# A change to a kernel

A Trainium2 kernel in raw Bass. Each change is traced through the code before it is run; then its result is given, and at the end why.

## The inputs

From the reference program:

~~~python
D_MODEL = 1024
BATCH = 1
SEQ = 512
DEPTH = 2
N_MEM = 256
BLOCK_Q = 128
MIX_WIDTH = D_MODEL
MEM_WIDTH = D_MODEL // 4
MAIN_WIDTH = MIX_WIDTH - MEM_WIDTH
MEM_HEADS = 4
MEM_DIM = MEM_WIDTH // MEM_HEADS
MLA_V = 64
MLA_HEADS = MAIN_WIDTH // MLA_V
MLA_NOPE = 64
MLA_ROPE = 32
MLA_QK = MLA_NOPE + MLA_ROPE
Q_LORA = 384
KV_LORA = 256
ROPE_THETA = 10000.0
MAX_POS_OFFSET = 4096
FOX_DIM = 64
FOX_HEADS = MAIN_WIDTH // FOX_DIM
EPS = 1e-6
N_A = (DEPTH + 1) // 2
N_B = DEPTH // 2
A_IN = Q_LORA + KV_LORA + MLA_ROPE + MEM_WIDTH + MIX_WIDTH
B_IN = 3 * MAIN_WIDTH + FOX_HEADS + MEM_WIDTH + MIX_WIDTH
DEPTH_2 = 1
CHUNK = 64
SSD_HEADS = 16
SSD_HEAD_DIM = 64
SSD_INNER = SSD_HEADS * SSD_HEAD_DIM
SSD_GROUPS = 2
SSD_STATE = 128
SSD_CONV = 4
SSD_SCAN_CHUNK = CHUNK
CONV_DIM = SSD_INNER + 2 * SSD_GROUPS * SSD_STATE
SB_HEADS = 16
SB_HEAD_DIM = 64
SB_INNER = SB_HEADS * SB_HEAD_DIM
SB_BLOCK = 128
N_BRANCH = 2
IN_COLS = sum(IN_SIZES)
_drawn_inputs = setup_inputs
def setup_inputs(seed=0):
    out = dict(first_inputs(seed))
    for name, value in second_inputs(seed + 1).items():
        if name != "x":
            out[name + "_2"] = value
    return out
def setup_inputs(seed=0):
    import zlib
    import numpy as np
    out = dict(_drawn_inputs(seed))
    spreads = {}
    factors = {'norm_post': 4.422,
     'mem_norm': 7.424,
     'q_norm_a': 6.038,
     'kv_norm_a': 3.917,
     'b_gate_2': 46.847,
     'conv_b_2': 17.932,
     'd_skip_2': 139.691,
     'norm_pre_2': 4.692,
     'dt_bias_2': 2.819,
     'a_log_2': 3.979,
     'ssd_norm_2': 23.935,
     'norm_post_2': 7.132}
    for name, (base, spread) in spreads.items():
        noise = np.random.default_rng([zlib.crc32(name.encode()), seed]).standard_normal(out[name].shape)
        drawn = base * np.exp(spread * noise) if base else spread * noise
        out[name] = __import__('jax').numpy.asarray(drawn.astype(out[name].dtype))
    for name, factor in factors.items():
        out[name] = (out[name] * factor).astype(out[name].dtype)
    return out
~~~

## The kernel

This version passes the check below. Parts that the changes do not touch are left out, as marked.

~~~python
from contextlib import ExitStack
import numpy as np
import concourse.bass as bass
from concourse import mybir
P = 128
F32 = mybir.dt.float32
I32 = mybir.dt.int32
BF16 = mybir.dt.bfloat16
F32R = mybir.dt.float32r
ALU = mybir.AluOpType
ACT = mybir.ActivationFunctionType
AX = mybir.AxisListType
ds = bass.ds
D = 1024
T = 512
MB = T // P
# ... lines 17 to 19 left out
MEM_W, MAIN_W = D // 4, D - D // 4
HD = 64
MEM_H, A_H, B_H = MEM_W // HD, MAIN_W // HD, MAIN_W // HD
NOPE, ROPE = 64, 32
QK_A = NOPE + ROPE
HALF = ROPE // 2
Q_LORA, KV_LORA = 384, 256
# ... lines 27 to 30 left out
C_H, C_G, C_N, TAPS = 16, 2, 128, 4
# ... lines 32 to 39 left out
PIECE = 1024
RAW = 4
class Count:
    def __init__(self, sem):
        self.sem, self.total = sem, 0
# ... lines 45 to 50 left out
        self.sem, self.base = sem, base
    def __call__(self, n):
        return self.sem, n + self.base
class Projection:
# ... lines 55 to 59 left out
        self.width = width
        self.pieces = pieces
        self.piece0 = piece0
        self.before = before
        self.turn = (2 if loop else n) * len(pieces)
        self.product = product
# ... lines 66 to 72 left out
        self.evac = evac
        self.heads = heads
        self.by_block = by_block
        self.parts = parts
    def done_after(self, k, q, g):
        if self.by_block == q // len(self.pieces):
            return self.before + self.groups * len(self.pieces) * self.by_block + \
                len(self.pieces) * g + q % len(self.pieces) + 1
        return self.before + self.groups * q + g + 1 + self.groups * self.turn * k
# ... lines 82 to 95 left out
        self.parts = parts
# ... lines 97 to 113 left out
        self.add = add
# ... lines 115 to 129 left out
        self.steps = [(p, b) for p, X in enumerate(pairs) for b in ((3, 0, 2, 1) if X.causal else (0, 1, 2, 3))]
# ... lines 131 to 147 left out
def turns(eng, n, emit, after=(None, None)):
# ... lines 149 to 158 left out
def build(nc, i, out):
    ctx = ExitStack()
    with ctx:
# ... lines 162 to 170 left out
        w_raw = [sb(f"w_raw{n}", [P, PIECE]) for n in range(RAW)]
# ... lines 172 to 229 left out
        AV = MAIN_W // 2
# ... lines 231 to 294 left out
        w_high, w_rest = count("w_high"), count("w_rest")
# ... lines 296 to 298 left out
        C = {n: count(n) for n in (
            "product", "evac", "sq", "root", "rinv", "scaled", "turned", "high_act", "normed",
            "post_sq", "post_gain", "post_sum", "post_root", "post_out", "post_add",
            "exped",
            "pair_scores", "lowest", "inverse", "weights", "weights_turned", "weights_in", "valued",
            "gated", "gated_hi", "gated_lo")}
# ... lines 305 to 308 left out
        def project(w, c0, width, n, groups, product, dst, func=ACT.Copy, loop=False, evac=True, first=0,
# ... lines 310 to 330 left out
            return Projection(n=n, groups=groups, width=width, pieces=of_chunk, piece0=piece0, before=before,
                              product=product, dst=dst, func=func, loop=loop, w=w, c0=c0, parity=parity,
                              banks_free=banks_free, evac=C["evac"].take(n * groups) if evac else None, heads=heads, by_block=by_block, parts=parts)
        def chunk_turns(eng, S, emit, after=(None, None)):
# ... lines 335 to 345 left out
        def tokens_by(k0=0):
            def product(x, w, kk, g):
# ... lines 348 to 355 left out
        def project_sp(sp, S):
            def emit(k, s):
                for j, (r0, r) in enumerate(S.pieces):
                    q = s * len(S.pieces) + j
                    p = S.piece0 + q
                    if p >= RAW or not isinstance(k, int) or k:
                        sp.wait_ge(w_rest.sem, p - RAW + 1 + S.turn * k)
                    if S.heads:
                        heads_in(sp, S.w, p, r0, r, S.width, s * S.heads[1], *S.heads)
                        continue
                    if S.parts:
                        parts_in(sp, S, p, r0, r)
                        continue
                    src = S.w.rearrange("(k p) n -> p k n", p=P)[:, r0:r0 + r, ds(S.c0 + (2 * k + s) * S.width, S.width)]
                    sp.dma_start(w_raw[p % RAW][:, 0:r * S.width].rearrange("p (k n) -> p k n", k=r),
                                 src).then_inc(w_in[p % RAW].sem, 16)
            chunk_turns(sp, S, emit)
        def heads_in(sp, w, p, r0, r, width, h0, stride, n, c0):
            to = w_raw[p % RAW][:, 0:r * width].rearrange("p (k h c) -> p k h c", k=r, h=n)
            src = w.rearrange("(k p) (h c) -> p k h c", p=P, c=stride)[:, r0:r0 + r, h0:h0 + n, c0:c0 + width // n]
            parts = min(r, n)
            for x in range(parts):
                a, b = (to[:, :, x], src[:, :, x]) if n == parts else (to[:, x], src[:, x])
                sp.dma_start(a, b).then_inc((w_in if x == parts - 1 else w_parts)[p % RAW].sem, 16)
        def parts_in(sp, S, p, r0, r):
            to = w_raw[p % RAW][:, 0:r * S.width].rearrange("p (k n) -> p k n", k=r)
            src, at = S.w.rearrange("(k p) n -> p k n", p=P)[:, r0:r0 + r], 0
            for c0, n in S.parts:
                done = w_in if at + n == S.width else w_parts
                sp.dma_start(to[:, :, at:at + n], src[:, :, c0:c0 + n]).then_inc(done[p % RAW].sem, 16)
# ... lines 386 to 388 left out
        def w_at(p):
            if p in apart:
                size = pieces[p][0] * pieces[p][1]
                return tuple(w_more[:, n:n + size] for n in apart[p])
            return w_hi[p % 2], w_lo[p % 2]
        def piece_size(S, k, q):
            if isinstance(k, int):
                p = S.piece0 + S.turn * k + q
                return pieces[p][0] * pieces[p][1] if p < len(pieces) else 0
            return S.width * S.pieces[q % len(S.pieces)][1]
        def high_part(act, p, size, more=0):
            act.wait_ge(w_in[p % RAW].sem, 16 * (p // RAW + 1) + more)
            if p in more_at:
# ... lines 402 to 407 stand in the diff
                to = slice(0, size // 2)
                nc.gpsimd.tensor_tensor(lo[:, to], w_raw[p % RAW][:, to], hi[:, to].bitcast(F32),
                                        ALU.subtract).then_inc(w_begun.sem, 1)
                to = slice(size // 2, size)
# ... lines 412 to 419 stand in the diff
            size = pieces[p][0] * pieces[p][1]
            dve.wait_ge(w_high.sem, p + 1)
            dve.wait_ge(w_rest.sem, p)
            nc.vector.tensor_tensor(lo[:, 0:size], w_raw[p % RAW][:, 0:size], hi[:, 0:size].bitcast(F32),
                                    ALU.subtract).then_inc(w_rest.sem, 1)
        def split_ahead_act(act, S, k, q):
            size = piece_size(S, k, q + 2)
            if size:
                if S.piece0 + q + 2 in FOUR_HOMES:
                    act.wait_ge(C["product"].sem, S.done_after(k, q - 1, S.groups - 1) if q else S.before)
                else:
                    act.wait_ge(C["product"].sem, S.done_after(k, q, S.groups - 1))
                high_part(act, S.piece0 + q + 2, size, S.turn // RAW * 16 * k if S.loop else 0)
        def project_pool(pool, S, early=None, at=None):
            def emit(k, s):
                for j in range(len(S.pieces)):
# ... lines 436 to 440 left out
                    size = piece_size(S, k, q + 2)
                    if S.piece0 + q + 2 in rest_on_dve:
                        continue
                    if size:
                        if S.piece0 + q + 1 in rest_on_dve:
                            pool.wait_ge(w_rest.sem, S.piece0 + q + 2)
                        pool.wait_ge(w_high.sem, S.piece0 + q + 3 + S.turn * k)
                        rest(S.piece0 + q + 2, size)
            chunk_turns(pool, S, emit)
        def project_pe(pe, S, acts=None, ready=None, between=None, turns_in=(), also=None, after=(None, None), first_order=None, last_bank_free=None, begun=False):
            if S.banks_free > 0:
                pe.wait_ge(C["evac"].sem, S.banks_free)
            def emit(k, s):
# ... lines 454 to 460 left out
                for j, block in each:
# ... lines 462 to 467 left out
                    elif not block:
                        pe.wait_ge(w_rest.sem, p + 1 + S.turn * k)
                    wh, wl = (w[:, 0:r * S.width].rearrange("p (k n) -> p k n", k=r) for w in w_at(p))
# ... lines 471 to 474 left out
                    for g in in_order if block is None else (block,):
                        if last_bank_free and isinstance(k, int) and k == 0 and q == 0 and g == 1:
                            pe.wait_ge(*last_bank_free)
                        if acts and isinstance(k, int) and k == 0 and q == 0:
                            pe.wait_ge(*acts.normed((acts.order.index(g) + 1) * len(acts.parts)))
                        for kk in range(r):
                            if halved and g == in_order[0] and kk == r // 2:
                                pe.wait_ge(w_rest.sem, p + 1)
                            if ready and isinstance(k, int) and k == 0 and s == 0 and g == in_order[0]:
                                pe.wait_ge(*ready(rows_before + kk + 1))
# ... lines 485 to 489 left out
                        mm.then_inc(C["product"].sem, 2 if begun and q < 2 and g == in_order[-1] else 1)
# ... lines 491 to 495 left out
        def project_act(act, S, take=None, first=None, between=None, freed=None, split=0, after=(None, None)):
            def emit(k, s):
                last = len(S.pieces) - 1
# ... lines 499 to 505 left out
                for g in range(S.groups if S.evac else 0):
                    act.wait_ge(C["product"].sem, S.done(k, s, g))
                    if take:
                        take(k, s, g)
                    else:
                        to = S.dst(S, k, s, g)
# ... lines 512 to 521 left out
        def norm_stage(src, blocks, norms, parts, gain, free=None, gain_in=None, rounds=True,
                       order=range(MB), places=range(MB), free_at=0, banks_free=None):
# ... lines 524 to 531 left out
        def wait_free(eng, N, m):
            if N.free and m >= N.free_at:
                eng.wait_ge(C["product"].sem, N.free.done_after(0, N.free.n * len(N.free.pieces) - 1, N.order[m]))
        def round_act(act, N, m):
            wait_free(act, N, m)
            t0 = N.order[m] * P
            for p, (a, c0, n, k0, b0) in enumerate(N.parts):
                act.wait_ge(*N.turned(m * len(N.parts) + p + 1))
# ... lines 540 to 601 left out
        def norm_low(dve, N, m):
            wait_free(dve, N, m)
            t0 = N.order[m] * P
            for p, (a, c0, n, k0, b0) in enumerate(N.parts):
                dve.wait_ge(*N.turned(m * len(N.parts) + p + 1))
                hi, lo = (t[:, k0:k0 + n, t0:t0 + P] for t in (acts_hi, acts_lo))
# ... lines 608 to 615 left out
        def out_act(act, O, S, before, N=None):
            def square(half, m):
                n = MB * half + m
                act.wait_ge(C["product"].sem, S.done(0, half, m))
# ... lines 620 to 636 left out
            def next_piece(n, used=None):
                size = piece_size(S, 0, 8 + n)
                if size:
                    if used:
                        act.wait_ge(C["product"].sem, S.done_after(0, used, MB - 1))
# ... lines 642 to 646 left out
            for q in (2, 3):
                act.wait_ge(C["product"].sem, S.done_after(0, q, MB - 1))
# ... lines 649 to 670 left out
        def post_dve(dve, O, row_ready, N=None):
# ... lines 672 to 676 left out
            for m in range(MB):
                dve.wait_ge(*O.sq(MB + m + 1))
                nc.vector.tensor_tensor(stat[:, 32 + m:33 + m], stat[:, 24 + m:25 + m],
                                        stat[:, 28 + m:29 + m], ALU.add).then_inc(O.sum.sem, 1)
# ... lines 681 to 686 left out
                for of in (slice(0, D),) if N or m < MB - 1 else (slice(0, D // 2), slice(D // 2, D)):
                    nc.vector.scalar_tensor_tensor(h[:, m, of], gate[:, m, of], stat[:, 36 + m:37 + m], h[:, m, of],
                                                   ALU.mult, ALU.add).then_inc(O.add.sem, 1)
# ... lines 690 to 701 left out
        def sweep_pe(pe, A, turn_in, counts, beside=None, lag=1, bank_free=None, begin_next=None, second=()):
            steps = len(A.steps)
# ... lines 704 to 728 left out
            def turn_w(i):
                if not 0 <= i < 2 * steps:
# ... lines 731 to 738 left out
            def values(p):
# ... lines 740 to 743 left out
                if bank_free and p == 0:
                    pe.wait_ge(*bank_free)
# ... lines 746 to 753 left out
            for s in range(steps + 3) if lag == 2 else ():
                score(s)
                turn_w(2 * s - 4)
                turn_w(2 * s - 3)
                if s % 4 == 2:
                    values(s // 4 - 1)
                if beside:
# ... lines 761 to 768 stand in the diff
                turn_in(before)
                if beside:
                    beside(s)
                if s % 4 == 1:
                    values(s // 4 - 1)
                turn_w(2 * s - 2)
                turn_w(2 * s - 1)
                turn_in(after)
        def sweep_act(act, A, between, after, lag=1, copies_first=()):
            steps = len(A.steps)
            def exp(i):
                if i >= 2 * steps:
# ... lines 781 to 790 left out
            def collect_w(i):
                if not 0 <= i < 2 * steps:
# ... lines 793 to 800 left out
            copies_first = (*copies_first, steps - 4, steps - 3, steps - 1)
            for s in range(steps + lag):
                if s in copies_first:
                    collect_w(2 * s - 2 * lag)
                    collect_w(2 * s - 2 * lag + 1)
# ... lines 806 to 812 left out
        def sweep_dve(dve, A, after, lag=1, early=None):
            steps = len(A.steps)
# ... lines 815 to 844 left out
            for s in range(steps):
                if early:
                    early(s)
                if early and s < steps - 2:
# ... lines 849 to 851 left out
                if not early and s < steps - 2:
                    lowest(2 * s + 2)
                share(2 * s + 1)
                if not early and s < steps - 2:
                    lowest(2 * s + 3)
                if s == steps - 2:
                    lowest(2 * s + 2)
                    lowest(2 * s + 3)
                if s % 4 == lag:
                    weigh(s // 4 - 1)
                after(s)
            for c in range(2, len(A.pairs) - 1):
# ... lines 864 to 873 stand in the diff
                                     start=j + kk + t == 0, stop=False)
        def gated_high(act, A, c):
            at = A.pairs[c].slot
            act.wait_ge(*A.gated(c + 1))
            nc.scalar.activation(acts_hi[:, at, :], gateT[:, at, :], ACT.Copy).then_inc(A.high.sem, 1)
        def gated_low(dve, A, c):
            at = A.pairs[c].slot
            dve.wait_ge(*A.high(c + 1))
            dve.wait_ge(*A.gated(c + 1))
            nc.vector.tensor_tensor(acts_lo[:, at, :], gateT[:, at, :], acts_hi[:, at, :].bitcast(F32),
                                    ALU.subtract).then_inc(A.low.sem, 1)
        def by_mem(x, w, kk, g):
            return w[:, g * P:(g + 1) * P], x[:, kk, 0:N_MEM]
        def mem_by(x, w, kk, g):
            return x[:, kk, g * P:(g + 1) * P], w
# ... lines 889 to 899 left out
        def scale_mem(dve):
            for m in range(MEMB):
# ... lines 902 to 907 left out
                for a in range(2):
                    of = slice(512 * a, 512 * a + 512)
# ... lines 910 to 918 left out
        def mem_part(a, m):
            hi, lo = (t[:, 4 * a:4 * a + 4, m * P:(m + 1) * P] for t in (acts_hi, acts_lo))
# ... lines 921 to 934 left out
        pA_v = project(i["w_kv_up_a"][0], 0, A_H // 2 * HD, 2, MB, tokens_by(Q_LORA // P), None,
                       heads=(2 * HD, A_H // 2, HD))
        products[0] -= 2 * MB
        pA_qk = project(i["w_q_up_a"][0], 0, P, A_H, 1, by_tokens, None, evac=False, heads=(QK_A, 2, 0),
# ... lines 939 to 944 left out
        MP = MEM_H // 2
# ... lines 946 to 958 left out
        def copy_rope(pool, p):
            pool.wait_ge(rope_made.sem, p // 2 + 2)
            pool.wait_ge(*attA.scored(4 * (MP + p - 1)))
            pool.wait_ge(w_rest.sem, pA_qk.piece0 + 2 * p + 2)
# ... lines 963 to 969 left out
        def mla_pair(p):
            rope_in = (rope_made.sem, 2) if p == 0 else (rope_act.sem, 2) if p == 1 else (rope_copied.sem, 2 * p - 2)
            second_in = ((qk_second.sem, 2 * p + 2 - BY_BOTH),) if p else ()
            return Pair(MB, True, lambda e: aqT2[e][p % 2], lambda e: akT2[e][p % 2],
                        lambda c, e: a_v[p // 3][:, c, (2 * p % 6 + e) * HD:(2 * p % 6 + e + 1) * HD], p,
                        ((qk_made.sem, 2 * p + 2), rope_in, pA_v.evac(2 * MB)) + second_in)
        attA = sweep_stage([mem_pair(p, 0) for p in range(MP)] + [mla_pair(p) for p in range(A_H // 2)])
# ... lines 977 to 1011 left out
        def lat_high(act, j):
            act.wait_ge(C["product"].sem, pA_gate.done_after(0, 6 + j, 1))
# ... lines 1014 to 1016 left out
        def lat_low(dve):
            for c in range(LATS):
                dve.wait_ge(lat_hi.sem, c + 1)
                nc.vector.tensor_tensor(acts_lo[:, c, :], lat_rows[:, c, :], acts_hi[:, c, :].bitcast(F32),
                                        ALU.subtract).then_inc(lat_lo.sem, 1)
        def rope_columns(k, s, g):
            to = a_qr[:, g, :].rearrange("p (u i j c) -> p u i j c", i=2, j=2, c=ROPE)
            of = bank_of(pA_qr, s, g)[:, 0:A_H * ROPE].rearrange("p (u j i c) -> p u i j c", i=2, j=2, c=ROPE)
            nc.scalar.activation(to[:, :, 0], of[:, :, 1], ACT.Copy)
            nc.scalar.activation(to[:, :, 1], of[:, :, 0], ACT.Copy).then_inc(pA_qr.evac.sem, 1)
        def rotate(eng, link, x1, x2, y1, y2, c, s, t):
            for n, (x, f) in enumerate(((x1, c), (x2, s), (x2, c), (x1, s))):
                ins = eng.tensor_tensor(t[n], x, f, ALU.mult)
            link(ins)
            eng.tensor_tensor(y1, t[0], t[1], ALU.subtract)
            return eng.tensor_tensor(y2, t[2], t[3], ALU.add)
        def rotate_q(pool, link):
            pool.wait_ge(sem["rope_trig"], 1)
            pool.wait_ge(*pA_qr.evac(MB))
            for m in range(MB):
# ... lines 1037 to 1039 left out
                ins = rotate(nc.gpsimd, link, x1, x2, x1, x2, b[0], b[1], rot)
                if m < MB - 1:
                    link(ins)
            ins.then_inc(sem["rope_done"], 1)
        def mla_sp(sp):
            S = pA_qk
            for q in range(S.n):
                p = S.piece0 + q
                sp.wait_ge(w_rest.sem, p - RAW + 1)
                if q % 2:
                    heads_in(sp, i["w_kv_up_a"][0], p, 0, KV_LORA // P, P, q - 1, 2 * HD, 2, 0)
                else:
                    heads_in(sp, i["w_q_up_a"][0], p, 0, Q_LORA // P, P, q, QK_A, 2, 0)
# ... lines 1053 to 1058 stand in the diff
            return a_v[u // MB][:, u % MB, :], bank[v_bank(u)][:, 0:AV]
        def mla_pe(pe):
            S = pA_qk
            done = [0]
            def turn_rope(u):
                if u == 0:
# ... lines 1065 to 1075 left out
            def project_head(q, x):
                p, kk, t = S.piece0 + q, x // 3, x % 3
                last = (QN, KN)[q % 2] - 1
                if x == 0:
                    pe.wait_ge(w_rest.sem, p + 1)
# ... lines 1081 to 1088 left out
                mm = nc.tensor.matmul(bank[0][:, :], w[:, kk * P:(kk + 1) * P],
                                      acts[:, kk + (0, Q_LORA // P)[q % 2], :], start=x == 0, stop=x == last)
                if x == last:
                    mm.then_inc(C["product"].sem, 1)
            def v_unit(u):
                c, g = u // MB, u % MB
                if g == 0:
                    pe.wait_ge(w_rest.sem, pA_v.piece0 + c + 1)
                if u >= 2:
                    pe.wait_ge(*pA_v.evac(u))
                wh, wl = (w[:, 0:2 * AV].rearrange("p (k n) -> p k n", k=2) for w in w_at(pA_v.piece0 + c))
                for x in range(6):
                    kk, t = x // 3, x % 3
                    mm = nc.tensor.matmul(bank[v_bank(u)][:, 0:AV],
                                          (acts_hi, acts_hi, acts_lo)[t][:, Q_LORA // P + kk, g * P:(g + 1) * P],
                                          (wh, wl, wh)[t][:, kk, :], start=x == 0, stop=x == 5)
                mm.then_inc(v_made.sem, 1)
            def beside(s):
                if s in V_STEPS:
                    v_unit(2 + V_STEPS.index(s))
            def turn_in(n):
# ... lines 1110 to 1119 left out
            def counts(s):
                if s < 4:
                    return (5, 4, 3, 3)[s]
                if s < 4 * MP:
                    return 1
                if s < 4 * (MP + A_H // 2 - 1):
                    return (QN, 0, KN, 0)[s % 4]
                return 0
# ... lines 1128 to 1134 stand in the diff
            S = pA_qk
            last = 4 * (MP + A_H // 2 - 1)
            def collect(q):
                p = q // 2
                act.wait_ge(C["product"].sem, S.done_after(0, q, 0))
                if p >= 2:
                    act.wait_ge(*attA.scored(4 * (MP + p - 1)))
                for e in range(2 if q < BY_BOTH else 1):
                    rows = slice(e * HD, (e + 1) * HD)
                    ins = nc.scalar.activation((aqT2, akT2)[q % 2][e][p % 2][rows], bank[0][rows, :], ACT.Copy,
                                               scale=(QK_A ** -0.5, 1.0)[q % 2])
                ins.then_inc(qk_made.sem, 1)
            def rope_keys():
                act.wait_ge(sem["head_turned"], 1)
                for e in range(2):
                    rows = key_rows(e, 1)
                    ins = nc.scalar.activation(akT2[e][1][rows], bank[0][rows, :], ACT.Copy)
                ins.then_inc(rope_act.sem, 1)
            def rope_queries():
                act.wait_ge(sem["head_turned"], 2)
                act.wait_ge(rope_made.sem, 2)
                for e in range(2):
                    rows = rope_rows(e)
                    ins = nc.scalar.activation(aqT2[e][1][rows], bank[0][rows, :], ACT.Copy, scale=QK_A ** -0.5)
                ins.then_inc(rope_act.sem, 1)
            def after(s):
                if s in V_STEPS[4:]:
                    keep_v(2 + V_STEPS.index(s))
                if s < 4 and s % 2:
                    collect(s // 2)
                    split_ahead_act(act, S, 0, s // 2)
                if s == 4:
                    rope_keys()
                if s == 5:
# ... lines 1169 to 1175 stand in the diff
                act.wait_ge(v_made.sem, u + 1)
                nc.scalar.activation(to, of, ACT.Copy).then_inc(pA_v.evac.sem, 1)
            def between(s):
                if 4 * MP < s <= last and s % 2:
                    split_ahead_act(act, S, 0, head_of_step(s - 1))
            keep_v(0)
            keep_v(1)
            sweep_act(act, attA, between, after, lag=2, copies_first=range(4 * MP + 1, last, 2))
            for c in range(4, len(attA.pairs)):
                gated_high(act, attA, c)
        def mla_dve(dve):
            last = 4 * (MP + A_H // 2 - 1)
            def collect_second(q):
                p, rows = q // 2, slice(HD, 2 * HD)
                dve.wait_ge(C["product"].sem, pA_qk.done_after(0, q, 0))
                if p >= 2:
                    dve.wait_ge(*attA.scored(4 * (MP + p - 1)))
                nc.vector.tensor_scalar((aqT2, akT2)[q % 2][1][p % 2][rows], bank[0][rows, :],
                                        (QK_A ** -0.5, 1.0)[q % 2], None, ALU.mult).then_inc(qk_second.sem, 1)
            def early(s):
                if s in V_STEPS[:4]:
                    v = 2 + V_STEPS.index(s)
                    to, of = store_v(v)
                    dve.wait_ge(v_made.sem, v + 1)
                    nc.vector.tensor_copy(to, of).then_inc(pA_v.evac.sem, 1)
                if 4 * MP <= s < last and s % 2 == 0:
                    collect_second(head_of_step(s))
                u = s - 4
                if 0 <= u < RG + 1:
                    dve.wait_ge(sem["head_turned"], u + 1)
                    if u < 2:
                        for e in range(2):
                            rows = rope_rows(e) if u else key_rows(e, 0)
                            ins = nc.vector.tensor_scalar((akT2, aqT2)[u][e][0][rows], bank[0][rows, :],
                                                          QK_A ** -0.5 if u else 1.0, None, ALU.mult)
                    else:
                        ins = nc.vector.tensor_scalar(q_ropeT[u - 1], bank[0][:, :].rearrange("p (m t) -> p m t", m=MB),
# ... lines 1213 to 1225 stand in the diff
        pre.append(norm_stage(h, MB, whole, whole_parts, G_PRE[1], pA_out, (gain_in.sem, 16)))
        wb = i["w_in_b"][0]
        VW = MAIN_W // 2
        pB_v = project(wb, 2 * MAIN_W, VW, 1, MB, tb, to_columns(b_v), by_block=0)
        pB_vf = project(wb, 2 * MAIN_W + VW, VW + B_H, 1, MB, tb, None)
        pB_qm = project(wb, 3 * MAIN_W + B_H, MEM_W, 1, 2, by_tokens, to_rows(q_memT))
        pB_gate = project(wb, 3 * MAIN_W + B_H + MEM_W, 256, 4, 2, by_tokens, to_rows(gateT), ACT.Silu)
# ... lines 1233 to 1243 left out
        attB = sweep_stage([mem_pair(p, 1) for p in range(MP)] + [fox_pair(p) for p in range(B_H // 2)])
# ... lines 1245 to 1253 left out
        def fox_sp(sp):
            S = pB_qk
            for q in range(S.n):
                p = S.piece0 + q
                sp.wait_ge(w_rest.sem, p - RAW + 1)
                c0 = q % 2 * MAIN_W + q // 2 * P
                sp.dma_start(w_raw[p % RAW][:, :].rearrange("p (k n) -> p k n", k=KD),
                             S.w.rearrange("(k p) n -> p k n", p=P)[:, :, c0:c0 + P]).then_inc(w_in[p % RAW].sem, 16)
# ... lines 1262 to 1269 left out
        def fox_pe(pe):
            S = pB_qk
            done = [0]
            def turn_in(n):
                for _ in range(n):
                    q, x = done[0] // 24, done[0] % 24
                    p, kk, t = S.piece0 + q, x // 3, x % 3
                    if x == 0:
                        pe.wait_ge(w_rest.sem, p + 1)
# ... lines 1279 to 1282 left out
                    mm = nc.tensor.matmul(bank[0][:, :], w[:, kk * P:(kk + 1) * P], acts[:, kk, :],
                                          start=x == 0, stop=x == 23)
                    if x == 23:
                        mm.then_inc(C["product"].sem, 1)
                    done[0] += 1
            def counts(s):
                if s < 4 * MP:
                    return (0, 16, 8, 8, 8, 8, 5, 5)[s]
# ... lines 1291 to 1297 stand in the diff
                p = q // 2
                act.wait_ge(C["product"].sem, S.done_after(0, q, 0))
                if p >= 2:
                    act.wait_ge(*attB.scored(4 * (MP + p - 1)))
                nc.scalar.activation((qT2, kT2)[q % 2][p % 2], bank[0][:, :], ACT.Copy,
                                     scale=(HD ** -0.5, 1.0)[q % 2]).then_inc(qk_in.sem, 1)
            ended_at = {2: 0, 5: 1}
            ended_at.update((4 * MP + 2 * n, 2 + n) for n in range(S.n - 2))
            last = 4 * (MP + B_H // 2 - 1)
            def after(s):
# ... lines 1308 to 1310 left out
                if s == last:
                    act.wait_ge(C["product"].sem, S.done_after(0, S.n - 1, 0))
                for c in {1: (0, 1), 2: (2,), 3: (3,)}.get(s - last, ()):
                    gated_high(act, attB, c)
            sweep_act(act, attB, lambda s: None, after, lag=2)
            for c in range(4, len(attB.pairs)):
                gated_high(act, attB, c)
        def fox_dve(dve):
            def after(s):
                if s == 4 * (MP + B_H // 2 - 1):
                    dve.wait_ge(C["product"].sem, pB_qk.done_after(0, pB_qk.n - 1, 0))
                if s == 4 * (MP + B_H // 2 - 1):
                    rest_dve(dve, pB_out.piece0 + 1)
                if s == 4 * (MP + B_H // 2 - 1) + 1:
                    gated_low(dve, attB, 0)
                    gated_low(dve, attB, 1)
            sweep_dve(dve, attB, after, lag=2)
        pB_out = project(i["w_out"][1], 0, 512, 2, MB, tb, None, evac=False, first=3, by_block=1)
        post.append(post_stage())
        pre.append(norm_stage(h, MB, whole, whole_parts, G_PRE[2], pB_out, (gain_in.sem, 32)))
# ... lines 1331 to 1333 left out
        ZW = 256
        pC_zd = project(wc, Z0, ZW + C_H, 1, MB, tb, lambda S, k, s, g: z_left[g][:, 0:ZW], by_block=0,
                        parts=((Z0, ZW), (DT0, C_H)), rows_each=2)
# ... lines 1337 to 1362 left out
        sem = {n: c.sem for n, c in misc.items()}
        def chain(eng, name):
            def link(ins):
                misc[name].total += 1
                ins.then_inc(sem[name], 1)
# ... lines 1368 to 1372 left out
        def ssd_act(act):
# ... lines 1374 to 1409 left out
            for f in range(XT):
# ... lines 1411 to 1413 left out
                to = c_x[:, f // 2, f % 2 * 512:f % 2 * 512 + 512] if f < 2 * MB else \
                    c_B[:, f - 2 * MB].rearrange("p m n -> p (m n)")
                nc.scalar.activation(to, bank[OB + (f + 2) % 4][:, :], ACT.Copy).then_inc(sem["xT_out"], 1)
# ... lines 1417 to 1452 left out
        def beside_pe(pe, slot):
            before = sum(BESIDE[:slot])
            for x in range(before, before + BESIDE[slot]):
                q, g, kk, t = x // 24, x // 6 % 4, x // 3 % 2, x % 3
# ... lines 1457 to 1468 left out
                    mm.then_inc(C["product"].sem, 1)
        def beside_act(act, slot):
            for q in ended(slot):
                c = q // 4
                if q % 4 == 3:
# ... lines 1474 to 1478 left out
                    for g in range(MB):
                        act.wait_ge(C["product"].sem, pC_z.done_after(0, q, g))
                        to = (z_left[g][:, ZW:512], z_right[:, g], s_v[:, g, 0:512], s_v[:, g, 512:1024])[c]
# ... lines 1482 to 1590 left out
        def choose_pool(link):
# ... lines 1592 to 1597 left out
            for a in range(PARTS):
                ins = nc.gpsimd.affine_select(out=chosen[:, C_H:C_H + MB], in_=chosen[:, C_H:C_H + MB],
# ... lines 1600 to 1604 left out
        def ssd_dve(dve, link):
            S = pC_x
            for g in range(MB):
                dve.wait_ge(*pC_zd.evac(g + 1))
                ins = nc.vector.tensor_tensor(c_u[:, g], bank_of(pC_zd, 0, g)[:, ZW:ZW + C_H], dtb_row, ALU.add)
# ... lines 1610 to 1617 left out
            def emit(k, s):
                for g in range(S.groups):
                    n = s * S.groups + g
                    src, to, taps = x_in[n % 2], acc[n % 2], conv_taps(4 * k + n)
# ... lines 1622 to 1626 left out
                    for t in range(1, TAPS):
                        dve.wait_ge(sem["conv_in"], 3 * n + t + 12 * k)
                        ins = nc.vector.scalar_tensor_tensor(to, src[:, t:t + T], taps[t], to, ALU.mult, ALU.add)
                        ins.then_inc(sem["conv_in" if t < TAPS - 1 else "conv_acc"], 1)
            def split_sums():
# ... lines 1632 to 1635 left out
                for a in range(PARTS):
                    if a:
                        link(nc.vector.tensor_tensor(left_over[a], left_over[a - 1], acs_parts[:, :, a - 1], ALU.subtract))
                    ins = nc.vector.tensor_copy(acs_parts[:, :, a], left_over[a])
# ... lines 1640 to 1643 left out
            for m in range(MB):
                dve.wait_ge(sem["xT_out"], 2 * m + 2)
                ins = nc.vector.tensor_tensor(c_xdt[:, m].rearrange("p (h d) -> p h d", d=HD),
# ... lines 1647 to 1737 left out
        def stick_pool(pool):
            S = pC_qk
            def low(q):
                size = piece_size(S, 0, q + 2)
# ... lines 1742 to 1767 left out
        def stick_pe(pe):
            S = pC_qk
            done = [0]
            def turn_in(n):
                for _ in range(n):
                    q, x = done[0] // 24, done[0] % 24
                    p, kk, t = S.piece0 + q, x // 3, x % 3
# ... lines 1775 to 1783 left out
                        mm.then_inc(C["product"].sem, 1)
# ... lines 1785 to 1834 left out
        def stick_act(act):
            S = pC_qk
            def collect(q):
                p = q // 2
                if q >= S.n:
                    act.wait_ge(C["product"].sem, S.done_after(0, q, 0))
# ... lines 1841 to 1843 left out
                act.wait_ge(C["product"].sem, S.done_after(0, q, 0))
# ... lines 1845 to 1887 left out
        def stick_dve(dve):
# ... lines 1889 to 1894 left out
            for n in range(2):
                ins = nc.vector.memset(left[n][:, T:T + 1], 1.0)
            ins.then_inc(sem["scan_one"], 1)
# ... lines 1898 to 1914 left out
        def high_rows(act, S, j, rows, ready, made):
            act.wait_ge(C["product"].sem, S.done_after(0, (S.n - 1) * len(S.pieces) + j, S.groups - 1))
# ... lines 1917 to 1919 left out
        def low_rows(dve, j, rows, made, rest_made):
            for c in range(4 * j, 4 * j + 4):
                dve.wait_ge(sem[made], c + 1)
                nc.vector.tensor_tensor(acts_lo[:, c, :], rows(c), acts_hi[:, c, :].bitcast(F32),
                                        ALU.subtract).then_inc(sem[rest_made], 1)
# ... lines 1925 to 1939 left out
        def gates_dve(dve):
# ... lines 1941 to 1943 left out
            for s in range(4):
                if s == 3:
                    low_rows(dve, 0, n_row, "n_hi", "n_lo")
                for g in range(2):
                    n = 8 + 2 * s + g
                    dve.wait_ge(C["product"].sem, pC_sb.done(0, s, g))
# ... lines 1950 to 1953 left out
            for s in range(4):
                if s == 3:
                    low_rows(dve, 0, gate_row, "m_hi", "m_lo")
                for g in range(2):
                    n = 2 * s + g
                    dve.wait_ge(C["product"].sem, pC_ssd.done(0, s, g))
                    nc.vector.tensor_tensor(gate_row(n), bank_of(pC_ssd, s, g)[:, :], gate_row(n),
                                            ALU.mult).then_inc(pC_ssd.evac.sem, 1)
                    dve.wait_ge(*pC_ssd.evac(n + 1))
                    dve.wait_ge(*pC_sb.evac(n + 1))
                    nc.vector.tensor_tensor(gate_row(n), gate_row(n), gate_row(8 + n),
                                            ALU.add).then_inc(sem["merged"], 1)
# ... lines 1966 to 1972 stand in the diff
                if S is not pC_out:
                    size = piece_size(S, 0, 9 + n)
# ... lines 1975 to 1980 stand in the diff
        @block.sync
        def _(sp):
            for m in range(MEMB):
                sp.dma_start(mem_in[:, m, :], i["mem"][0, m * P:(m + 1) * P, :]).then_inc(loaded_mem[m].sem, 16)
            for n, S in enumerate(p_mem):
                project_sp(sp, S)
                for m in pre[0].order[2 * n:2 * n + 2]:
                    sp.dma_start(h[:, m, :], i["x"][0, m * P:(m + 1) * P, :]).then_inc(loaded_x[m].sem, 16)
            for S in (pA_lat, pA_qm, pA_gate, pA_qr, pA_v):
                project_sp(sp, S)
            mla_sp(sp)
            for S in (pA_out, pB_v, pB_vf, pB_qm, pB_gate):
                project_sp(sp, S)
            fox_sp(sp)
            for S in (pB_out, pC_zd, pC_x, pC_z, pC_zr, pC_v, pC_zs):
# ... lines 1996 to 1999 left out
            for m in range(MB - 1):
                sp.wait_ge(*post[2].add(m + 1))
                sp.dma_start(out[0, m * P:(m + 1) * P, :], h[:, m, :]).then_inc(stored.sem, 16)
            for a in range(2):
                sp.wait_ge(*post[2].add(MB + a))
# ... lines 2005 to 2008 left out
        def _(pool):
# ... lines 2010 to 2018 left out
            for t, cmp, fill, base, step, chan in (
# ... lines 2020 to 2023 left out
                ins = nc.gpsimd.affine_select(out=t[:, :], in_=t[:, :], pattern=[[step, P]], compare_op=cmp,
                                              fill=fill, base=base, channel_multiplier=chan)
            ins.then_inc(consts.sem, 1)
# ... lines 2027 to 2035 left out
            for m in range(MB):
                ins = nc.gpsimd.tensor_copy(k_rep[:, m, :].rearrange("p (a c) -> p a c", c=ROPE),
                                            k_rot[:, m, :].unsqueeze(1).to_broadcast([P, P // ROPE, ROPE]))
            ins.then_inc(k_roped.sem, 1)
# ... lines 2040 to 2051 left out
            pool.wait_ge(*attB.lowest(8 * (MP + 1)))
# ... lines 2053 to 2064 left out
        def _(act):
# ... lines 2066 to 2072 left out
            for a, m in MEM_ORDER:
                act.wait_ge(*pre_mem.turned(2 * m + a + 1))
                hi, _, of = mem_part(a, m)
                nc.scalar.activation(hi, of, ACT.Copy).then_inc(pre_mem.high_act.sem, 1)
# ... lines 2077 to 2113 left out
            act.wait_ge(C["product"].sem, pA_qr.done_after(0, 0, MB - 1))
# ... lines 2115 to 2123 left out
            act.wait_ge(sem["gates_in"], 1)
# ... lines 2125 to 2137 left out
        def _(dve):
# ... lines 2139 to 2141 left out
            for n, (a, m) in enumerate(MEM_ORDER):
                hi, lo, of = mem_part(a, m)
# ... lines 2144 to 2191 left out
            nc.vector.scalar_tensor_tensor(f_log, f_pre, -1.0, f_pre, ALU.mult, ALU.min).then_inc(sem["gates_in"], 1)
# ... lines 2193 to 2248 left out
~~~

## The check

Each version is built for the chip and then run in the instruction-level simulator with its race detector on. The run must end, and the outputs must be finite and agree with the reference within bounds. A version can fail by a data race, a semaphore race, a deadlock, NaN or inf, wrong values, a read of memory that it has not written, or a refusal by the build. The simulator fills memory that was never written with NaN and refuses most reads of bytes that still belong to an earlier tile.

## Change 1, to the kernel above

~~~diff
--- before.py
+++ after.py
@@ -402,6 +402,7 @@
                 act.wait_ge(w_parts[p % RAW].sem, more_at[p])
             nc.scalar.activation(w_at(p)[0][:, 0:size], w_raw[p % RAW][:, 0:size], ACT.Copy).then_inc(w_high.sem, 1)
         HALVED = 2
+        in_quarters = set()
         def rest(p, size):
             hi, lo = w_at(p)
             if p < HALVED:
@@ -412,8 +413,11 @@
                 nc.gpsimd.tensor_tensor(lo[:, to], w_raw[p % RAW][:, to], hi[:, to].bitcast(F32),
                                         ALU.subtract).then_inc(w_rest.sem, 1)
                 return
-            nc.gpsimd.tensor_tensor(lo[:, 0:size], w_raw[p % RAW][:, 0:size], hi[:, 0:size].bitcast(F32),
-                                    ALU.subtract).then_inc(w_rest.sem, 1)
+            parts = 4 if p in in_quarters else 1
+            for n in range(parts):
+                to = slice(n * size // parts, (n + 1) * size // parts)
+                ins = nc.gpsimd.tensor_tensor(lo[:, to], w_raw[p % RAW][:, to], hi[:, to].bitcast(F32), ALU.subtract)
+            ins.then_inc(w_rest.sem, 1)
         rest_on_dve = set()
         def rest_dve(dve, p):
             hi, lo = w_at(p)
@@ -761,8 +765,7 @@
                     beside(s)
                 if s < steps:
                     turn_in(counts(s))
-                elif s < steps + 2:
-                    begin_next(s - steps)
+                begin_next(s)
             for s in range(steps + 2) if lag == 1 else ():
                 score(s)
                 before, after = counts(s)
@@ -864,10 +867,10 @@
                 gated_low(dve, A, c)
             weigh(len(A.pairs) - 1)
             gated_low(dve, A, len(A.pairs) - 1)
-        def begin_out(pe, S, A, j):
-            pe.wait_ge(w_rest.sem, S.piece0 + j + 1)
-            wh, wl = (w[:, 0:2 * S.width].rearrange("p (k n) -> p k n", k=2) for w in w_at(S.piece0 + j))
-            for kk in range(2):
+        def begin_out(pe, S, A, parts):
+            for j, kk in parts:
+                pe.wait_ge(w_rest.sem, S.piece0 + j + 1)
+                wh, wl = (w[:, 0:2 * S.width].rearrange("p (k n) -> p k n", k=2) for w in w_at(S.piece0 + j))
                 pe.wait_ge(*A.low(2 * j + kk + 1))
                 for t, (x, w) in enumerate(((acts_hi, wh), (acts_hi, wl), (acts_lo, wh))):
                     nc.tensor.matmul(bank_of(S, 0, 0)[:, :], x[:, S.pieces[j][0] + kk, 0:P], w[:, kk, :],
@@ -1053,6 +1056,8 @@
         QN, KN = Q_LORA // P * 3, KV_LORA // P * 3
         QKN = QN + KN
         V_STEPS = (0, 1, 2, 3, 4, 5)
+        EARLY_ROWS = (13, 17)
+        OUT_STEPS = {28: ((0, 0), (0, 1)), 30: ((1, 0),), 32: ((1, 1),)}
         def v_bank(u):
             return 6 + u if u < 2 else 1
         def store_v(u):
@@ -1128,7 +1133,7 @@
             v_unit(0)
             v_unit(1)
             pe.wait_ge(*pA_qr.evac(MB))
-            sweep_pe(pe, attA, turn_in, counts, beside, lag=2, bank_free=pA_v.evac(2 * MB), begin_next=lambda j: begin_out(pe, pA_out, attA, j))
+            sweep_pe(pe, attA, turn_in, counts, beside, lag=2, bank_free=pA_v.evac(2 * MB), begin_next=lambda s: begin_out(pe, pA_out, attA, OUT_STEPS.get(s, ())))
         def head_of_step(s):
             return 2 * (s // 4 - MP) + 2 + s % 4 // 2
         def mla_act(act):
@@ -1169,7 +1174,7 @@
                     rope_queries()
                 if 4 * MP <= s < last and s % 2 == 0:
                     collect(head_of_step(s))
-                for c in {1: (0, 1), 2: (2,), 3: (3,)}.get(s - last, ()):
+                for c in {EARLY_ROWS[0]: (0,), EARLY_ROWS[1]: (1,), last + 2: (2,), last + 3: (3,)}.get(s, ()):
                     gated_high(act, attA, c)
             def keep_v(u):
                 to, of = store_v(u)
@@ -1213,13 +1218,8 @@
                                                       QK_A ** -0.5, None, ALU.mult)
                     ins.then_inc(rope_made.sem, 1)
             def after(s):
-                if s == last:
-                    dve.wait_ge(C["product"].sem, pA_qk.done_after(0, pA_qk.n - 1, 0))
-                if s == last:
-                    rest_dve(dve, pA_out.piece0 + 1)
-                if s == last + 1:
-                    gated_low(dve, attA, 0)
-                    gated_low(dve, attA, 1)
+                if s - 1 in EARLY_ROWS:
+                    gated_low(dve, attA, EARLY_ROWS.index(s - 1))
             sweep_dve(dve, attA, after, lag=2, early=early)
         pA_out = project(i["w_out"][0], 0, 512, 2, MB, tb, None, evac=False, first=3, by_block=1)
         post = [post_stage()]
@@ -1291,7 +1291,7 @@
                 if s < 4 * (MP + B_H // 2 - 1) - 1:
                     return (14, 10, 14, 10)[s % 4]
                 return 0
-            sweep_pe(pe, attB, turn_in, counts, lag=2, second=(pB_gate.evac(2 * MB), (sem["gates_in"], 1)), begin_next=lambda j: begin_out(pe, pB_out, attB, j))
+            sweep_pe(pe, attB, turn_in, counts, lag=2, second=(pB_gate.evac(2 * MB), (sem["gates_in"], 1)), begin_next=lambda s: begin_out(pe, pB_out, attB, {32: ((0, 0), (0, 1)), 33: ((1, 0), (1, 1))}.get(s, ())))
         def fox_act(act):
             S = pB_qk
             def collect(q):
@@ -1966,7 +1966,7 @@
             low_rows(dve, 1, gate_row, "m_hi", "m_lo")
         for n, at in enumerate((0, 3072)):
             apart[pA_v.piece0 + n] = (at, at + 2 * AV)
-        rest_on_dve.update(S.piece0 + 1 for S in (pA_out, pB_out))
+        rest_on_dve.add(pB_out.piece0 + 1)
         for S in (pA_out, pB_out, pC_out):
             for n in range(2):
                 apart[S.piece0 + 4 + n] = (2 * PIECE * n, 2 * PIECE * n + PIECE)
@@ -1975,6 +1975,8 @@
                     apart[S.piece0 + 9 + n] = (2 * PIECE * n, 2 * PIECE * n + size)
             if S is not pC_out:
                 apart[S.piece0 + 8] = (4 * PIECE, 4 * PIECE + piece_size(S, 0, 8))
+        for S, next_S in ((pA_qk, pA_out),):
+            in_quarters.update(range(S.piece0 + 2, next_S.piece0 + 2))
         n = pieces[pC_zd.piece0][0] * pieces[pC_zd.piece0][1]
         apart[pC_zd.piece0 + 3] = (n * 2, 2 * PIECE + n * 2)
         block = ctx.enter_context(nc.Block())
~~~

### Trace

1. The hunks in order.
 - `rest`: pieces in `in_quarters` are subtracted on Pool in four column slices, with one `w_rest` increment on the last.
 - `sweep_pe`, lag 2: `begin_next(s)` now runs on every step, where it ran only at `steps` and `steps + 1`.
 - `begin_out`: takes a list of (j, kk). Touches `w_rest`, `A.low`, `acts_hi`, `acts_lo` and `bank_of(S, 0, 0)`.
 - `EARLY_ROWS = (13, 17)`; `OUT_STEPS` puts (0,0),(0,1) at 28, (1,0) at 30 and (1,1) at 32.
 - `mla_act`: `gated_high` for c = 0, 1 moves to steps 13, 17; c = 2, 3 stay at 30, 31.
 - `mla_dve`: the product wait, `rest_dve` and `gated_low` 0, 1 at `last`, `last + 1` go; `gated_low` 0, 1 run at 14, 18.
 - `fox_pe`: the same begin work at steps 32 and 33.
 - `rest_on_dve` loses `pA_out.piece0 + 1`; `in_quarters` gets `pA_qk.piece0 + 2` to `pA_out.piece0 + 1`.

2. Numbers. MEM_W = 256, so MEM_H = 4 and MP = 2; MAIN_W = 768, so A_H = 12. attA has 2 + 6 = 8 pairs of four blocks each: steps = 32, `last` = 4 * (2 + 6 - 1) = 28. The PE loop is `range(steps + 3)`, s = 0..34.

3. Quarters. For size 1024 the slices are 0:256, 256:512, 512:768, 768:1024. For 384 they are 96 wide. Floor division covers every size without gap or overlap. Does one increment on the fourth cover the first three? The Trainium skill's GPSIMD page says each Q7 core starts instruction N+1 only after its share of N, and that completion needs all eight cores. Each core writes its own 16 partitions, so the fourth completing implies the earlier three. No quarter reads another. Closed.

4. Piece `pA_out.piece0 + 1` moves to Pool. `split_ahead_act` runs at odd s up to 27: `head_of_step(26)` = 2 * (6 - 2) + 2 + 1 = 11, so it makes the high half of `pA_qk.piece0 + 13`. The head projection has two pieces per MLA pair, 12 in all, so this is `pA_out.piece0 + 1`. Pool at q = 11 waits `w_high` at `S.piece0 + q + 3` and calls `rest`. If the piece is not in FOUR_HOMES, `high_part` waited on the product of head 11, which also frees the low half; if it is, that list is left out. Order of `w_rest` increments: Pool makes this one and the neighbours in program order. Nothing found here.

5. Removed product wait on DVE. `collect_second(11)` at s = 26 already does `dve.wait_ge(C["product"].sem, pA_qk.done_after(0, q, 0))` with q = 11, the same count. Later `gated_low` writes to rows 0..4 of `acts_lo` stay ordered after the head matmuls.

6. Early rows. `low(1)` and `low(2)` pair with kk = 0, 1 of the first out piece, so that piece holds the slots of the two memory pairs. The MLA pairs hold slots 0..5 (argument `p`), which puts the memory pairs at 6 and 7. The head matmuls read `acts` rows 0..2 and 3..4 only, so writing rows 6, 7 at steps 13..18 does not touch them. Earlier readers of these rows fall under the cumulative product waits in `collect` and `collect_second`.

7. Supply of the early rows. `weigh(s // 4 - 1)` at s % 4 == 2 gives pair 0 at DVE step 6 and pair 1 at step 10. `gated_high` waits `A.gated(1)` at ACT step 13 and `A.gated(2)` at 17. DVE consumes them at 14 and 18, via `EARLY_ROWS.index(s - 1)` = 0 and 1. The increments of `high` still come in order 0, 1, 2, 3, 4 onward. No cycle in these.

8. Out bank at s = 28. The definition of `bank_of` is left out. If it is bank 0, are the readers of head 11 done? PE runs `score(28)` first. Step 28 begins pair 7, MLA pair 5, whose listed waits include `(qk_made.sem, 12)` and `(qk_second.sem, 12 - BY_BOTH)`. Those count the ACT and DVE reads of bank 0 for head 11. For bank 0 it closes; another bank cannot be judged from the printed lines.

9. PE at s = 28: parts (0,0),(0,1) wait `w_rest` at `pA_out.piece0 + 1` (ACT step 25, then Pool) and `A.low(1)`, `A.low(2)` (DVE steps 14, 18). All are met from work before PE step 28. PE passes.

10. PE at s = 30: `OUT_STEPS.get(30)` = ((1, 0),). The wait is `pe.wait_ge(*A.low(2 * j + kk + 1))` = `A.low(3)`. Who makes the third increment? `gated_low` for c = 2. `after(s)` in `mla_dve` now makes only c = 0 and 1. The next is in `sweep_dve`: `for c in range(2, len(A.pairs) - 1):` with `gated_low(dve, A, c)`, at the indentation of `for s in range(steps):`, so after DVE has finished s = 0..31.

11. Can DVE finish steps 30 and 31 while PE stands at step 30? At s = steps - 2 = 30 it runs `lowest(2 * s + 2)` and `lowest(2 * s + 3)`, units 62 and 63, which belong to step 31. At s = 31 it runs `share(63)`. These units come from `score(31)`. In the lag-2 loop `score(s)` stands at the head of iteration s, and `begin_next(s)` at its end. PE issues iteration 31 only after the wait inside iteration 30 is met. The bodies of `score`, `lowest` and `share` are left out, but softmax of unit 63 cannot be formed before its scores exist; the same index relation `turn_w(2 * s - 4)` shows that step s holds units 2s and 2s + 1.

12. Could the wait be met otherwise? `A.low` is incremented in the printed code only by `gated_low`, one per pair. ACT does `gated_high` for c = 2 at step 30, but that only feeds `high`. So PE waits for DVE's `low(3)`, DVE waits for `score(31)`, and `score(31)` sits behind PE's wait. The cycle does not depend on timing.

13. Remaining places. (1,1) at s = 32 asks for `low(4)`, after all 32 scores are issued, so that placement alone has no cycle. Fox places j = 0 at 32 and j = 1 at 33, also after `score(31)`, with `rest_dve` still on DVE for `pB_out.piece0 + 1`. Calls with other s give an empty tuple.

14. Weighing. The quarters, the moved split and the early rows close; the bank choice closes if the bank is bank 0. The wait on `A.low(3)` at PE step 30 precedes the score that DVE needs before it can reach `gated_low(2)`. This holds on every schedule and gives no data fault first. The forecast is a deadlock in the MLA sweep.

Verdict before the run: it deadlocks (chance of passing: 4 in 100).

### Result

The version deadlocked.

~~~text
DeadlockException: Deadlock detected!
simulate(): machine quiescent with 42 timeline(s) still parked — deadlock:
  core 0 I-162: parked on SemWait { wait: SyncWait { sync_type: semaphore, id: 122, ant_name: Some("w_rest"), wait_mode: sem_ge_imm, wait_value: Some(43), wait_reg: None }, receive_overhead_ns: 0 }
  core 0 I-1893: parked on SemWait { wait: SyncWait { sync_type: semaphore, id: 146, ant_name: Some("weights_turned"), wait_mode: sem_ge_imm, wait_value: Some(59), wait_reg: None }, receive_overhead_ns: 4 }
  core 0 I-4529: parked on SemWait { wait: SyncWait { sync_type: semaphore, id: 142, ant_name: Some("pair_scores"), wait_mode: sem_ge_imm, wait_value: Some(32), wait_reg: None }, receive_overhead_ns: 7 }
  core 0 I-703: parked on SemWait { wait: SyncWait { sync_type: semaphore, id: 121, ant_name: Some("w_high"), wait_mode: sem_ge_imm, wait_value: Some(43), wait_reg: None }, receive_overhead_ns: 35 }
[cut]
~~~

## Trying a fix

Steps 10 to 12 found it. `pair_scores` at 32 fits the missing `score(31)`; `weights_turned` at 59 fits the turn of unit 58 in PE step 31. PE stands at step 30 on `A.low(3)`. The other lines likely follow; the list is cut. The repair moves (1, 0) behind the last score.

~~~diff
--- before.py
+++ after.py
@@ -1058,5 +1058,5 @@
         V_STEPS = (0, 1, 2, 3, 4, 5)
         EARLY_ROWS = (13, 17)
-        OUT_STEPS = {28: ((0, 0), (0, 1)), 30: ((1, 0),), 32: ((1, 1),)}
+        OUT_STEPS = {28: ((0, 0), (0, 1)), 32: ((1, 0), (1, 1))}
         def v_bank(u):
             return 6 + u if u < 2 else 1
~~~

At step 32 PE has issued every score and turned units through 61, so DVE can leave its sweep and make `low(3)` and `low(4)`; ACT makes the matching `high` at steps 30 and 31. The order of the parts and every count stay. The fox sweep already begins at 32. Risks are the out bank at step 28, likely bank 0, and a left-out buffer wait in `share` that would need unit 62 turned. Both look small. Chance of passing: 85 in 100.

The patched version passed the check.

The run confirms that the cycle is gone and that `A.low(3)` and `A.low(4)` at step 32 bring no new one; nothing was run on a chip. The patch cures the fault. It gives up the start of (1, 0) at step 30 and keeps (0, 0) and (0, 1) at 28. The worries over the bank and over a buffer wait in `share` were guesses at left-out lines. The pass does not prove the quarters or the early rows singly.

## Why change 1 failed

The rule comes from the code: PE's stream is in order, so a wait at the end of iteration 30 of the lag-2 loop holds back `score(31)`, and a count that DVE makes only after its step loop, which needs that score, cannot be awaited there. The printed part of the message shows the waits for PE's step 31; that PE itself stands on `A.low(3)` is read from the code. The kernel before the change was protected because `elif s < steps + 2` began at step 32. By the code's semaphores a chip would hang too (not run); the Trainium skill's page on debugging hangs lists unsatisfiable waits as a cause.

The trace in hindsight. The forecast was right, and steps 10 to 12 decided it. Step 4 names `high_part` for the product wait, which stands in `split_ahead_act` just before it calls `high_part`. Step 11 inferred from names what the left-out bodies of `score`, `lowest` and `share` need; the message supports it. Step 6 inferred slots 6 and 7 for the memory pairs, and step 8 left `bank_of` open. The patched version passes with (0, 0) and (0, 1) still at step 28 and the early rows at 13 and 17, so the check finds no fault there; the definitions stay unseen. The quarters of step 3 also stand in the patched version.

To carry over. When a wait is moved earlier into a software-pipelined loop, find the point at which the other engine makes the awaited count, and check that reaching it needs nothing, directly or through another engine, that the waiting engine issues after the wait.
